# A change to a kernel

A Trainium2 kernel in raw Bass. Each change is traced through the code before it is run; then its result is given, and at the end why.

## The inputs

From the reference program:

~~~python
D_MODEL = 1024
BATCH = 1
SEQ = 256
DEPTH = 1
GROUP_HEADS = 4
HEAD_DIM = 64
GROUP_WIDTH = GROUP_HEADS * HEAD_DIM
N_GROUPS = 4
D_MIX = N_GROUPS * GROUP_WIDTH
IN_SIZES = (GROUP_WIDTH, GROUP_WIDTH, GROUP_WIDTH, GROUP_WIDTH, GROUP_HEADS, GROUP_HEADS, GROUP_WIDTH, GROUP_WIDTH, GROUP_WIDTH, GROUP_WIDTH, GROUP_WIDTH, GROUP_WIDTH, GROUP_WIDTH, GROUP_WIDTH, GROUP_WIDTH, GROUP_WIDTH)
N_IN = sum(IN_SIZES)
MLSTM_F_OFFSET = 4 * GROUP_WIDTH + GROUP_HEADS
MLSTM_CHUNK = 64
HGRN_CHUNK = 64
SCONV_WIDTH = 3
MOBA_BLOCK = 256
MOBA_TOPK = 3
MOBA_QCHUNK = 32
REL_BUCKETS = 32
REL_MAX_DIST = 128
N_MEM = 256
CROSS_HEADS = 4
CROSS_HEAD_DIM = 128
CROSS_WIDTH = CROSS_HEADS * CROSS_HEAD_DIM
D_FF = 2816
FFN_CONV_WIDTH = 3
RMS_EPS = 1e-6
NEG_BIG = -1e30
FOX_HEADS = 8
NSA_HEADS = 8
NSA_GROUPS = 2
NSA_HPG = NSA_HEADS // NSA_GROUPS
BRANCH_WIDTH = 512
N_BRANCH = 2
N_NSA_BRANCH = 3
ROPE_DIM = HEAD_DIM // 4
ROPE_THETA = 500000.0
Q_BLOCK = 128
CMP_LEN = 32
def setup_inputs(seed=0):
    out = dict(first_inputs(seed))
    for name, value in second_inputs(seed + 1).items():
        if name != "x":
            out[name + "_2"] = value
    return out
def setup_inputs(seed=0):
    import zlib
    import numpy as np
    out = dict(_drawn_inputs(seed))
    spreads = {}
    factors = {'mlstm_norm': 3.443,
     'hgrn_norm': 3.324,
     'ffn_conv_b': 8.0,
     'norm_mix_2': 8.0,
     'fox_f_bias_2': 64.0,
     'nsa_cmp_pos_2': 8.0,
     'norm_ffn_2': 8.0,
     'peer_u_2': 2.932,
     'norm_final_2': 8.122}
    for name, (base, spread) in spreads.items():
        noise = np.random.default_rng([zlib.crc32(name.encode()), seed]).standard_normal(out[name].shape)
        drawn = base * np.exp(spread * noise) if base else spread * noise
        out[name] = jnp.asarray(drawn.astype(out[name].dtype))
    for name, factor in factors.items():
        out[name] = (out[name] * factor).astype(out[name].dtype)
    return out
~~~

## The kernel

This version passes the check below. Parts that the changes do not touch are left out, as marked.

~~~python
from contextlib import ExitStack
import numpy as np
import concourse.bass as bass
from concourse import mybir
P = 128
T = 256
NT = T // P
DM = 1024
KC = DM // P
PC = 1024
NR = 4
NB = 4
HD = 64
EPS = 1e-6
# ... lines 15 to 17 left out
NCMP = 15
# ... lines 19 to 24 left out
U32 = mybir.dt.uint32
ALU = mybir.AluOpType
ACT = mybir.ActivationFunctionType
AX = mybir.AxisListType
GW = 256
O_MQ, O_MK, O_MV, O_MO = 0, GW, 2 * GW, 3 * GW
O_GI, O_GF = 4 * GW, 4 * GW + 4
O_C = 4 * GW + 8
O_CB, O_CC, O_CH, O_AQ, O_AK, O_AV, O_HQ, O_HF, O_HI, O_HG = (O_C + k * GW for k in range(10))
T1 = [("hf", O_HF), ("hq", O_HQ), ("mq", O_MQ), ("mk", O_MK), ("aq", O_AQ), ("ak", O_AK),
      ("cb", O_CB), ("cc", O_CC), ("ch", O_CH)]
R1 = [("mv", O_MV), ("hi", O_HI), ("av", O_AV), ("mo", O_MO), ("hg", O_HG)]
# ... lines 37 to 50 left out
COLS = {}
# ... lines 52 to 94 left out
ATT1 = att_units("moba")
ATT2 = att_units("cross")
ATT3 = att_units("fox") + att_units("cmp") + att_units("slc") + att_units("win")
UNITS = ATT1 + ATT2 + ATT3
HALF_AT = [22 * k // 14 for k in range(14)]
def merge_halves(i):
    return [(1 + k // 2, k % 2) for k, step in enumerate(HALF_AT) if step == i]
# ... lines 102 to 108 stand in the diff
    n = {}
    def job(name, sem):
        n[sem] = n.get(sem, 0) + 1
        out.append((name, sem, n[sem]))
    def attention(units, u0):
# ... lines 114 to 119 stand in the diff
                job(("pv", u0 + i - 2), "att_out")
    def norm(k):
        for c in range(4):
            job(("xn", k, c), "xT_ready")
# ... lines 124 to 151 stand in the diff
        job(("cq", i), "cq_copied")
    attention(ATT2, len(ATT1))
    job(("coT", 0), "coT_ready")
    job(("coT", 1), "coT_ready")
    norm(3)
    for f in range(FC):
        job(("up", f), "ffn_hidden")
    norm(4)
# ... lines 160 to 191 left out
JOBS = jobs()
JOB = {name: n for n, (name, _, _) in enumerate(JOBS)}
def build(nc, a):
    with ExitStack() as ctx:
        sems = {}
        def S(name):
            if name not in sems:
                sems[name] = ctx.enter_context(nc.semaphore(name))
            return sems[name]
        BASE = -(-nc.sbuf_base // 32) * 32
        def sb(name, at, n, dt=F32):
            return nc.alloc_sbuf_tensor_at("sb_" + name, [P, n], dt, offset=BASE + 4 * at)[:]
        small = sb("small", 0, 160)
# ... lines 205 to 207 left out
        at = 160 + wide
# ... lines 209 to 214 left out
        XH = sb("XH", at, KC * T, F32R).rearrange("p (c t) -> p c t", c=KC)
        XL = sb("XL", at + KC * T, KC * T, F32R).rearrange("p (c t) -> p c t", c=KC)
# ... lines 217 to 233 left out
        def K(name, lo=0, n=None):
            at, w = CONST[name]
            if at < 256:
                return fixc[:, at + lo:at + (w if n is None else lo + n)]
            at -= 256
            return const[:, at + lo:at + (w if n is None else lo + n)]
        def C(name, lo=0, n=1):
            at, _ = COLS[name]
            return cols[:, at + lo:at + lo + n]
        ident = K("ident")
# ... lines 244 to 257 left out
        yc = pl.take(2 * T).rearrange("p (c t) -> p c t", c=2)
        grow = pl.take(16).rearrange("p (t n) -> p t n", t=NT)
        t1 = pl.take(18 * T).rearrange("p (k t) -> p k t", k=18)
        TT = {name: t1[:, 2 * i:2 * i + 2, :] for i, (name, _) in enumerate(T1)}
        v1 = pl.take(NT * 4 * 65).rearrange("p (t h d) -> p t h d", t=NT, h=4)
        r1 = pl.take(4 * NT * GW).rearrange("p (k t n) -> p k t n", k=4, t=NT)
        RR = {"hi": r1[:, 0], "av": r1[:, 1], "mo": r1[:, 2], "hg": r1[:, 3]}
        rows1 = pl.take(7 * GW)
# ... lines 266 to 268 left out
        ckT = pl.take(4 * T).rearrange("p (k t) -> p k t", k=4)
        cv = pl.take(NT * 512).rearrange("p (t n) -> p t n", t=NT)
        ya = pl.take(NT * GW).rearrange("p (t n) -> p t n", t=NT)
        gi = pl.take(8 * T).rearrange("p (k t) -> p k t", k=8)
        ml = att[:, 0:5 * 512].rearrange("p (k n) -> p k n", k=5)
        EW, WT = ml[:, 0:2], ml[:, 2:5]
        hm = pl.take(NT * GW).rearrange("p (t n) -> p t n", t=NT)
        ho = pl.take(NT * GW).rearrange("p (t n) -> p t n", t=NT)
        hgD = pl.take(1024).rearrange("p (b n) -> p b n", b=2)
        hgX = pl.take(1024).rearrange("p (b n) -> p b n", b=2)
        hgA = pl.take(3 * 512).rearrange("p (k h t) -> p k h t", k=3, h=4)
        hk = pl.take(512)
        memr = area[:, pl.at - NT * DM:pl.at].rearrange("p (t d) -> p t d", t=NT)
        pad = pl.take(2 * 258).rearrange("p (k t) -> p k t", k=2)
        oc = hgD
        relv = gain[:, 0:512]
# ... lines 285 to 302 left out
        cb = pl.take(6 * T).rearrange("p (k t) -> p k t", k=6)
# ... lines 304 to 329 left out
        ch, cl = (z.rearrange("p (r t) -> p r t", r=2) for z in split("coef", pl, 2 * T))
        pl = Place(free)
        hot = pl.take(2 * 2 * 4 * NKEY).rearrange("p (b s q n) -> p b s q n", b=2, s=2, q=4)
        hm3 = hm.rearrange("p t (h d) -> p t h d", h=4)
        relvec = nc.dram_tensor("relvec", [4, P, 512], F32).ap()
        xkeep = nc.dram_tensor("xkeep", [P, NT * DM], F32).ap()
# ... lines 336 to 342 stand in the diff
        rc = small[:, 108:124].rearrange("p (q t h) -> p q t h", q=2, t=2)
        den = small[:, 124:132]
        wsum, wrec, wneg = small[:, 134:142], small[:, 142:150], small[:, 150:158]
        zero = small[0:1, 158:159]
        bank_ready = [S(f"bank{b}_ready") for b in range(NB)]
        def got(eng, name):
            n = JOB[name]
            eng.wait_ge(bank_ready[n % NB], n // NB + 1)
            return ring[:, n % NB, :]
        def stepper(eng, chain):
            counts = {}
            def link(ins, name=chain):
                counts[name] = counts.get(name, 0) + 1
                ins.then_inc(S(name), 1)
                eng.wait_ge(S(name), counts[name])
# ... lines 358 to 361 left out
        def _(sp):
# ... lines 363 to 385 left out
        def _(pe):
            mm = nc.tensor.matmul
            def bank(name):
                n = JOB[name]
                if n >= NB:
                    _, sem, value = JOBS[n - NB]
                    pe.wait_ge(S(sem), value)
                return ring[:, n % NB, :]
            def done(ins, name):
                ins.then_inc(bank_ready[JOB[name] % NB], 1)
            fences = [0]
            def fence(ins):
                fences[0] += 1
                ins.then_inc(S("pe_fence"), 1)
                pe.wait_ge(S("pe_fence"), fences[0])
# ... lines 401 to 413 left out
            def norm_T(k):
                pe.wait_ge(S("xn_ready"), k + 1)
                for c in range(4):
                    b = bank(("xn", k, c)).rearrange("p (c t) -> p c t", c=2)
                    for ci in range(2):
                        for t in range(NT):
                            ins = nc.tensor.transpose(b[:, ci, t * P:(t + 1) * P],
                                                      xn[:, t, (2 * c + ci) * P:(2 * c + ci + 1) * P], ident)
                    done(ins, ("xn", k, c))
            def proj_T(name, key):
                b = bank(name).rearrange("p (k t) -> p k t", k=2)
                for k in range(2):
                    q, r = piece(key, k)
                    for c in range(KC):
                        ins = mm3(b[:, k, :], part(r, lambda z: z[:, c * P:(c + 1) * P]), (XH[:, c, :], XL[:, c, :]),
                                  c == 0, c == KC - 1, q if c == 0 else 0)
                done(ins, name)
            def proj_R(name, key):
                b = bank(name).rearrange("p (t n) -> p t n", t=2)
                (q0, r0), (q1, r1_) = piece(key, 0), piece(key, 1)
                for t in range(NT):
                    tok = slice(t * P, (t + 1) * P)
                    for c in range(KC):
                        k = c % 4
                        q = q0 if (t, c) == (0, 0) else q1 if (t, c) == (1, 4) else 0
                        ins = mm3(b[:, t, :], (XH[:, c, tok], XL[:, c, tok]),
                                  part(r0 if c < 4 else r1_, lambda z: z[:, k * 256:(k + 1) * 256]),
                                  c == 0, c == KC - 1, q)
                done(ins, name)
# ... lines 443 to 457 left out
            def merge_half(j, t):
# ... lines 459 to 461 left out
                tok = slice(t * P, (t + 1) * P)
# ... lines 463 to 471 left out
            def gate_rows(name, w, n):
                b = bank(name)[:, 0:2 * n].rearrange("p (t n) -> p t n", t=2)
                for t in range(NT):
                    for c in range(KC):
                        tok = slice(t * P, (t + 1) * P)
# ... lines 477 to 486 left out
            def score(u):
                kind, t, heads, n = UNITS[u]
# ... lines 489 to 492 left out
                tok = slice(t * P, (t + 1) * P)
# ... lines 494 to 517 left out
            def turn(u):
                kind, t, heads, n = UNITS[u]
# ... lines 520 to 525 left out
            def pv(u):
                kind, t, heads, n = UNITS[u]
# ... lines 528 to 532 left out
                for i, h in enumerate(heads):
                    for j in range(nk):
# ... lines 535 to 542 left out
                        else:
                            at = (0 if kind == "slc" else P) + (h // 4) * HD
                            v = vv[:, j, at:at + HD]
                        ins = mm(b[:, i * d:(i + 1) * d], attT[0:k, u % 2, (i * nk + j) * P:(i * nk + j + 1) * P], v,
                                 start=j == 0, stop=j == nk - 1)
                done(ins, ("pv", u))
            def attention(units, u0):
# ... lines 550 to 555 stand in the diff
                    if 1 <= i <= len(units):
                        turn(u0 + i - 1)
                    if i >= 2:
                        pv(u0 + i - 2)
            pe.wait_ge(S("ld_const"), 16)
            norm_T(0)
            pe.wait_ge(S("xT_ready"), 4)
            pe.wait_ge(S("gw_split"), 1)
            gw1 = tuple(z[:, 0:64].rearrange("p (c n) -> p c n", c=KC) for z in (gwh, gwl))
            gate_rows(("gate",), gw1, 8)
            pe.wait_ge(S("grow_copied"), 1)
            b = bank(("gateT",)).rearrange("p (k t) -> p k t", k=2)
            for k in range(2):
# ... lines 569 to 592 stand in the diff
                    ins = mm(b[:, i * n:(i + 1) * n], sel4[0:4, h, :], gi[0:4, 6, tok], start=True, stop=True)
                done(ins, ("mD", u))
                b = bank(("mQK", u))
                for i in EVEN_ODD[len(heads)]:
                    h = heads[i]
                    if i == 1:
                        fence(ins)
                    r = slice((h % 2) * HD, (h % 2) * HD + HD)
# ... lines 601 to 635 stand in the diff
                if h == 1:
                    fence(ins)
                r = slice((h % 2) * HD, (h % 2) * HD + HD)
                at = (h // 2) * T
# ... lines 640 to 645 stand in the diff
                for h in range(4):
                    o = b[:, h * HD:(h + 1) * HD]
                    ins = mm(o, hgA[:, t, h, :], RR["hi"][:, t, h * HD:(h + 1) * HD], start=True, stop=t == 0)
# ... lines 649 to 656 stand in the diff
            pe.wait_ge(S("conv_split"), 1)
            proj_acc(1, [("mix", i) for i in range(4)], X2)
            norm_T(2)
            pe.wait_ge(S("xT_ready"), 12)
            for i in range(2):
                proj_T(("cq", i), ("cq", i))
            pe.wait_ge(S("cq_copied"), 2)
            attention(ATT2, len(ATT1))
            pe.wait_ge(S("att_out"), len(ATT1) + len(ATT2))
# ... lines 666 to 670 left out
            pe.wait_ge(S("xT_ready"), 16)
# ... lines 672 to 676 left out
            pe.wait_ge(S("xT_ready"), 20)
# ... lines 678 to 724 left out
            pe.wait_ge(S("att_out"), len(UNITS))
# ... lines 726 to 737 left out
            pe.wait_ge(S("xT_ready"), 24)
# ... lines 739 to 777 left out
            for q in range(NB):
                _, sem, value = JOBS[n0 - NB + q]
                if sem != "pad_free":
                    pe.wait_ge(S(sem), value)
# ... lines 782 to 805 left out
            def spread(n, b, q, r, start=False, stop=False):
                pe.wait_ge(S("lo_ready"), q + 1)
                pe.wait_ge(S("ex_coef"), n + 3)
                for t in range(NT):
                    tok = slice(t * P, (t + 1) * P)
# ... lines 811 to 835 left out
        def _(act):
# ... lines 837 to 848 left out
            def round_piece(q, r):
# ... lines 850 to 852 left out
                A(hi[:, r, :], raw[:, r, :], ACT.Copy).then_inc(S("hi_ready"), 1)
            def feed(key):
                q = 2 * SLOT_AT[key] + 2
                for q in (q, q + 1):
                    if q < npiece:
                        round_piece(q, q % NR)
            def norm_T(k, g):
                for c in range(4):
                    b = got(act, ("xn", k, c)).rearrange("p (c t) -> p c t", c=2)
                    A(XH[:, 2 * c, :], b[:, 0, :], ACT.Copy, scale=C(g, 2 * c))
                    link(A(XH[:, 2 * c + 1, :], b[:, 1, :], ACT.Copy, scale=C(g, 2 * c + 1)), "xh_ready")
# ... lines 864 to 870 left out
            def copy_job(name, dst, sem, func=ACT.Copy):
                b = got(act, name)
                link(A(dst, b[:, 0:dst.free_size()] if dst.ndim == 2 else
                       b.rearrange("p (k t) -> p k t", k=2)[:, :, 0:dst.shape[2]], func), sem)
            def merge_copy(j):
                act.wait_ge(S("merge_done"), j + 1)
                link(A(mg[:, :, j // 4, (j % 4) * 256:(j % 4) * 256 + 256],
                       acc[:, j % 4 // 2, j % 2, :].rearrange("p (t n) -> p t n", t=2), ACT.Copy), "merge_gated")
            def attention(units, u0):
                for i in range(len(units) + 1):
                    if i < len(units):
                        u = u0 + i
                        kind, t, heads, n = UNITS[u]
                        act.wait_ge(S("att_max"), u + 1)
                        for k in range(len(heads)):
# ... lines 886 to 891 stand in the diff
                            feed(("merge", j))
                    if i >= 1:
                        u = u0 + i - 1
                        kind, t, heads, n = UNITS[u]
                        b = got(act, ("turn", u))
                        k = min(n, P)
                        m = len(heads) * n // k * P
# ... lines 899 to 904 left out
            act.dma_start(rows1, bass.AP(a["rows1"].tensor, 0, [[0, P], [1, 7 * GW]])).then_inc(S("ld_rows1"), 16)
# ... lines 906 to 916 left out
            norm_T(0, "g_mix")
# ... lines 918 to 920 left out
            link(A(grow, got(act, ("gate",))[:, 0:16].rearrange("p (t n) -> p t n", t=2), ACT.Copy), "grow_copied")
            b = got(act, ("gateT",)).rearrange("p (k t) -> p k t", k=2)
            link(A(gi[0:4, 0, :], b[0:4, 0, :], ACT.Identity, bias=C("bi")[0:4]))
            link(A(gi[0:4, 1, :], b[0:4, 1, :], ACT.Identity, bias=C("bf")[0:4]), "gates_copied")
# ... lines 925 to 972 stand in the diff
            acc_squares(1)
            root(3)
            squares(x, 0, 1)
            load_gain(1, gain)
            root(4)
            norm_T(2, "g_cross")
# ... lines 979 to 1087 left out
            with act.Fori(0, AHEAD_TABLE // 4) as i:
                for j in range(4):
                    round_ahead(ROUTES_AT[1] + j, i)
                    for q in (2 * j, 2 * j + 1):
                        g = 8 * i + q
                        act.wait_ge(S("hot_used"), g + 3)
                        A(table[:, bass.ds(4 * g, 4), :], ring[:, q % NB, :].rearrange("p (t n) -> p t n", t=4),
                          ACT.Copy).then_inc(S("tabled"), 1)
# ... lines 1096 to 1138 left out
        def _(dve):
            link = stepper(dve, "dve_step")
            V = nc.vector
            tt, ts, stt = V.tensor_tensor, V.tensor_scalar, V.scalar_tensor_tensor
# ... lines 1143 to 1150 left out
            def rest_norm(k, g):
                for c in range(4):
                    b = got(dve, ("xn", k, c)).rearrange("p (c t) -> p c t", c=2)
                    rest[0] += 1
                    dve.wait_ge(S("xh_ready"), rest[0])
                    for ci in range(2):
                        ins = stt(out=XL[:, 2 * c + ci, :], in0=b[:, ci, :], scalar=C(g, 2 * c + ci),
                                  in1=XH[:, 2 * c + ci, :].bitcast(F32), op0=ALU.mult, op1=ALU.subtract)
                    link(ins, "xT_ready")
            def rest_turned(name, c, sem):
# ... lines 1161 to 1163 left out
                link(tt(XL[:, c:c + 2, :], b, XH[:, c:c + 2, :].bitcast(F32), ALU.subtract), sem)
            rest = [0]
            def remainder(q, r):
                dve.wait_ge(S("hi_ready"), q + 1)
                tt(lo[:, r, :], raw[:, r, :], hi[:, r, :].bitcast(F32), ALU.subtract).then_inc(S("lo_ready"), 1)
            def feed(key):
                q = 2 * SLOT_AT[key] + 2
                remainder(q, q % NR)
                remainder(q + 1, (q + 1) % NR)
# ... lines 1173 to 1179 left out
            def attention(units, u0):
                for i in range(len(units) + 2):
                    if i < len(units):
                        u = u0 + i
                        kind, t, heads, n = UNITS[u]
# ... lines 1185 to 1190 left out
                        if kind == "moba":
                            bias = (rel0 if t == 0 else rel1)[:, heads[0]:heads[0] + m, :]
                        elif kind == "cmp":
                            bias = K("maskC", t * NCMP, NCMP).unsqueeze(1).to_broadcast([P, m, n])
                        else:
                            bias = K("maskR", t * 256, n).unsqueeze(1).to_broadcast([P, m, n])
                        if kind == "cross":
                            link(ts(o, b, scale, None, ALU.mult), "att_scaled")
# ... lines 1199 to 1204 stand in the diff
                    if i >= 2:
                        u = u0 + i - 2
                        kind, t, heads, n = UNITS[u]
                        m = len(heads)
                        d = P if kind == "cross" else HD
                        dve.wait_ge(S("att_exp"), u + 1)
                        link(V.reciprocal(ars[:, 0:m], asum[:, u % 4, 0:m]))
# ... lines 1212 to 1217 left out
                        b = got(dve, ("pv", u))[:, 0:m * d].rearrange("p (h d) -> p h d", h=m)
                        r = ars[:, 0:m].unsqueeze(2).to_broadcast([P, m, d])
                        at = slice(heads[0] * d, (heads[0] + m) * d)
                        dst = {"moba": ya, "cross": oc, "fox": ofox}.get(kind, onsa)[:, t, at]
                        dst3 = dst.rearrange("p (h d) -> p h d", h=m)
                        if kind in ("slc", "win"):
                            o = ott[:, 0:m * d]
                            link(tt(o.rearrange("p (h d) -> p h d", h=m), b, r, ALU.mult))
# ... lines 1226 to 1241 stand in the diff
            gw = cols[:, COLS["wg1"][0]:COLS["wg1"][0] + 320]
            link(tt(gwl, gw, gwh.bitcast(F32), ALU.subtract), "gw_split")
            inv_root(1, 0)
            normed(x)
            for q in range(2):
                remainder(q, q)
            rest_norm(0, "g_mix")
# ... lines 1249 to 1253 left out
            link(V.tensor_copy(sel4[0:4], ident[0:4, 0:4].unsqueeze(2).to_broadcast([4, 4, P])), "sel_ready")
# ... lines 1255 to 1258 left out
            link(ts(row[3], row[1], 0.0, None, ALU.min))
            link(tt(row[3], row[3], row[2], ALU.subtract))
            link(V.memset(row[7], 1.0))
            feed(("T1", 1))
            link(V.tensor_tensor_scan(row[4], row[7], row[3], 0.0, ALU.mult, ALU.add))
            link(tt(row[2], row[0], row[4], ALU.subtract))
            link(V.memset(row[7], 0.0))
            feed(("T1", 2))
# ... lines 1267 to 1274 stand in the diff
            link(tt(lbw[:, 6:8], lbw[:, 4:6], lbw[:, 4:6], ALU.subtract))
            link(ts(lbw[:, 0:2], lbw[:, 6:8], -1.0, 1.0, ALU.mult, ALU.add))
            dve.wait_ge(S("t1_copied"), 2)
            g = TT["hf"].rearrange("p c t -> p (c t)")
            hq = TT["hq"].rearrange("p c t -> p (c t)")
            for c in range(2):
# ... lines 1281 to 1329 stand in the diff
                    B = 2 ** lv
                    h = B // 2
                    Dv, gv = D.rearrange("p (n b) -> p n b", b=B), g.rearrange("p (n b) -> p n b", b=B)
                    mid = gv[:, :, h - 1:h].to_broadcast([P, 512 // B, h])
                    tt(Dv[:, :, 0:h], mid, gv[:, :, 0:h], ALU.subtract)
                    if lv <= 6:
                        link(tt(Dv[:, :, h:B], gv[:, :, h:B], mid, ALU.subtract), "hg_d")
                    else:
                        link(V.tensor_copy(Dv[:, :, h:B], gv[:, :, h:B]), "hg_d")
                else:
                    Dv, gv = (z.rearrange("p (c k t) -> p c k t", c=2, k=4) for z in (D, g))
                    last = [gv[:, :, k, 63:64].to_broadcast([P, 2, 64]) for k in range(4)]
                    tt(Dv[:, :, 1, :], last[1], gv[:, :, 1, :], ALU.subtract)
                    V.tensor_copy(Dv[:, :, 2, :], gv[:, :, 2, :])
# ... lines 1344 to 1380 stand in the diff
            post_norm(3, 1)
            inv_root(4, 0)
            normed(x)
            rest_norm(2, "g_cross")
            for i in range(2):
                feed(("cq", i))
            attention(ATT2, len(ATT1))
# ... lines 1388 to 1590 left out
            def coefficients(n, b):
# ... lines 1592 to 1595 left out
                V.tensor_copy(ch[:, b % 2, :], g).then_inc(S("ex_step"), 1)
                dve.wait_ge(S("ex_step"), 2 * n + 2)
                tt(cl[:, b % 2, :], g, ch[:, b % 2, :].bitcast(F32), ALU.subtract).then_inc(S("ex_coef"), 1)
# ... lines 1599 to 1633 left out
        at, w = CONST[name]
# ... lines 1635 to 1645 left out
    oh = np.zeros((33, 512), np.float32)
# ... lines 1647 to 1654 left out
    lv = np.zeros((P, 8, P), np.float32)
# ... lines 1656 to 1670 left out
    cq, sq = rope(np.arange(T))
# ... lines 1672 to 1680 left out
    cc, sc = rope(end)
# ... lines 1682 to 1704 left out
    def slot(key):
        v = slot_rows(key)
        return blocks(v) if key[0] in ("T1", "ck", "cq", "up", "fq", "fk", "nq", "kk", "kc", "vc", "pq") else v
    def slot_rows(key):
        kind, i = key[0], (key[1] if len(key) > 1 else 0)
        s = span(256 * i)
        if kind in ("T1", "R1"):
            return chunked(w1, span((T1 if kind == "T1" else R1)[i][1]))
        if kind in ("ck", "cv", "cq"):
# ... lines 1714 to 1722 left out
        if kind in ("fq", "fk", "fv"):
# ... lines 1724 to 1728 left out
        if kind in ("kc", "vc"):
# ... lines 1730 to 1751 left out
        at, w = COLS[name]
# ... lines 1753 to 1771 left out
    rows1 = np.concatenate([b[o:o + GW] for _, o in R1] + [f["mlstm_norm"][0], f["hgrn_norm"][0]])
# ... lines 1773 to 1786 left out
~~~

## The check

Each version is built for the chip and then run in the instruction-level simulator with its race detector on. The run must end, and the outputs must be finite and agree with the reference within bounds. A version can fail by a data race, a semaphore race, a deadlock, NaN or inf, wrong values, a read of memory that it has not written, or a refusal by the build. The simulator fills memory that was never written with NaN and refuses most reads of bytes that still belong to an earlier tile. The race detector takes semaphore waits and drains, with what follows from them, as order. Queue order serves between TensorE's matmuls and transposes, except in the row-tile case below; on another engine it does not order a compute instruction's write after an earlier compute instruction's read, whatever the distance. It also counts as data races, when nothing orders them, two engines on one PSUM bank and 32-partition quadrant, reads included; two matmuls from different row tiles of one tiling mode into one bank and quadrant; and two Pool instructions in which different Q7 cores both read or both write the same 16 partitions, the cores being counted from each operand's start partition. A wait on an engine's compute instruction covers its earlier compute instructions. Most reads of SBUF or PSUM bytes last written under another tensor's name are refused, padding included.

## Change 1, to the kernel above

~~~diff
--- before.py
+++ after.py
@@ -102,7 +102,9 @@
 def merge_feeds(i):
     return [1 + k // 2 for k, step in enumerate(HALF_AT) if k % 2 and max(step, HALF_AT[k - 1] + 1) == i]
 LV = 8
-MEM_AT = {1: ("ck", 0), 2: ("ck", 1), 3: ("cv", 0), 4: ("cv", 1)}
+MEM = [("ck", 0), ("ck", 1), ("cv", 0), ("cv", 1)]
+IN1 = [("T1", i) for i in range(len(T1))] + [("R1", i) for i in range(len(R1))]
+Y_ORDER = (0, 2, 1)
 EVEN_ODD = {2: (0, 1), 4: (0, 2, 1, 3)}
 def jobs():
     out = []
@@ -114,6 +116,8 @@
         for i in range(len(units) + 2):
             if i < len(units):
                 job(("score", u0 + i), "att_scaled")
+            if u0 == 0 and i < len(MEM):
+                job(MEM[i], "ckv_copied")
             if 1 <= i <= len(units):
                 job(("turn", u0 + i - 1), "att_turned")
             if i >= 2:
@@ -124,28 +128,37 @@
     norm(0)
     job(("gate",), "grow_copied")
     job(("gateT",), "gates_copied")
-    for i in range(len(T1)):
-        job(("T1", i), "t1_copied")
-    for i in range(len(R1)):
-        job(("R1", i), "r1_copied")
-    norm(1)
+    def slot(k):
+        job(IN1[k], "t1_copied" if IN1[k][0] == "T1" else "r1_copied")
+    def level(lv):
+        for t in range(NT):
+            job(("hG", lv, t), "hg_kept")
+    slot(0)
+    slot(1)
     job(("bias",), "relvec_copied")
+    slot(2)
+    slot(3)
+    level(0)
+    for k in range(4, 11):
+        slot(k)
+        level(k - 3)
+    slot(11)
+    job(("hOff",), "hg_off")
     job(("mgT",), "mgT_copied")
-    for u in range(3):
+    job(("mD", 0), "ml_arg")
+    job(("mQK", 0), "ml_w")
+    slot(12)
+    for u in (1, 2):
         job(("mD", u), "ml_arg")
         job(("mQK", u), "ml_w")
+    slot(13)
+    norm(1)
     for t in range(NT):
         job(("mO", t), "ml_h")
-    for lv in range(LV):
-        for t in range(NT):
-            job(("hG", lv, t), "hg_kept")
-        if lv in MEM_AT:
-            job(MEM_AT[lv], "ckv_copied")
-    job(("hOff",), "hg_off")
     for t in range(NT):
         job(("hO", t), "hg_out")
     attention(ATT1, 0)
-    for i in range(3):
+    for i in Y_ORDER:
         job(("yT", i), "yT_ready")
     norm(2)
     for i in range(2):
@@ -336,7 +349,7 @@
         ahead = nc.dram_tensor("ahead", [AHEAD, P, T], F32).ap()
         ss, ms, rms, rstd = small[:, 0:4], small[:, 4:6], small[:, 6:8], small[:, 8:10]
         lbw = small[:, 10:18]
-        hnm, hnr = small[:, 18:26], small[:, 26:34]
+        hnm, hnr = (small[:, 18:26], small[:, 134:142]), (small[:, 26:34], small[:, 142:150])
         amx = small[:, 36:68].rearrange("p (b n) -> p b n", b=4)
         asum = small[:, 68:100].rearrange("p (b n) -> p b n", b=4)
         ars = small[:, 100:108]
@@ -550,6 +563,8 @@
                 for i in range(len(units) + 2):
                     if i < len(units):
                         score(u0 + i)
+                    if units is ATT1 and i < len(MEM):
+                        (proj_T if MEM[i][0] == "ck" else proj_R)(MEM[i], MEM[i])
                     if units is ATT3:
                         for j, t in merge_halves(i):
                             merge_half(j, t)
@@ -569,24 +584,26 @@
                 for t in range(NT):
                     ins = nc.tensor.transpose(b[0:4, k, t * P:(t + 1) * P], grow[:, t, 4 * k:4 * k + 4], ident)
             done(ins, ("gateT",))
-            for i in range(len(T1)):
-                proj_T(("T1", i), ("T1", i))
-            for i in range(len(R1)):
-                proj_R(("R1", i), ("R1", i))
-            norm_T(1)
-            pe.wait_ge(S("rel_ready"), 1)
-            done(mm(bank(("bias",))[0:4, :], C("rel", 0, 4)[0:33], K("oh")[0:33], start=True, stop=True), ("bias",))
-            pe.wait_ge(S("ml_rows"), 1)
-            pe.wait_ge(S("ml_em"), 1)
-            b = bank(("mgT",))
-            for q in range(2):
+            def input_slot(n):
+                (proj_T if IN1[n][0] == "T1" else proj_R)(IN1[n], IN1[n])
+            def level(lv):
+                pe.wait_ge(S("hg_x"), lv + 1)
                 for t in range(NT):
-                    i = 2 * q + t
-                    ins = nc.tensor.transpose(b[:, 4 * i:4 * i + 4], gi[0:4, 2 + q, t * P:(t + 1) * P], ident[0:4, 0:4])
-            done(ins, ("mgT",))
+                    b = bank(("hG", lv, t))
+                    for h in EVEN_ODD[4]:
+                        if h == 1:
+                            fence(ins)
+                        r = slice((h % 2) * HD, (h % 2) * HD + HD)
+                        at = (h // 2) * T + t * P
+                        if lv == 0:
+                            ks, qs = hk[r, at:at + P], TT["hq"][r, h // 2, t * P:(t + 1) * P]
+                        else:
+                            ks = qs = hgX[r, lv % 2, at:at + P]
+                        ins = mm(b[:, h * P:(h + 1) * P], ks, qs, start=True, stop=True)
+                    done(ins, ("hG", lv, t))
             ML = [(0, [0, 1], slice(0, T)), (0, [2, 3], slice(0, T)), (1, [0, 1, 2, 3], slice(P, T))]
-            pe.wait_ge(S("sel_ready"), 1)
-            for u, (s, heads, tok) in enumerate(ML):
+            def mlstm_unit(u):
+                s, heads, tok = ML[u]
                 n = tok.stop - tok.start
                 b = bank(("mD", u))
                 for i, h in enumerate(heads):
@@ -601,35 +618,17 @@
                     ins = mm(b[:, i * n:(i + 1) * n], TT["mk"][r, h // 2, s * P:(s + 1) * P], TT["mq"][r, h // 2, tok],
                              start=True, stop=True)
                 done(ins, ("mQK", u))
-            pe.wait_ge(S("ml_w"), 3)
-            pe.wait_ge(S("r1_copied"), 1)
-            for t in range(NT):
-                b = bank(("mO", t))
-                for h in range(4):
-                    o = b[:, h * 65:(h + 1) * 65]
-                    w0 = WT[:, h // 2, (h % 2) * T + t * P:(h % 2) * T + (t + 1) * P]
-                    ins = mm(o, w0, v1[:, 0, h, :], start=True, stop=t == 0)
-                    if t:
-                        ins = mm(o, WT[:, 2, h * P:(h + 1) * P], v1[:, 1, h, :], start=False, stop=True)
-                done(ins, ("mO", t))
-            for lv in range(LV):
-                pe.wait_ge(S("hg_x"), lv + 1)
-                for t in range(NT):
-                    b = bank(("hG", lv, t))
-                    for h in EVEN_ODD[4]:
-                        if h == 1:
-                            fence(ins)
-                        r = slice((h % 2) * HD, (h % 2) * HD + HD)
-                        at = (h // 2) * T + t * P
-                        if lv == 0:
-                            ks, qs = hk[r, at:at + P], TT["hq"][r, h // 2, t * P:(t + 1) * P]
-                        else:
-                            ks = qs = hgX[r, lv % 2, at:at + P]
-                        ins = mm(b[:, h * P:(h + 1) * P], ks, qs, start=True, stop=True)
-                    done(ins, ("hG", lv, t))
-                if lv in MEM_AT:
-                    pe.wait_ge(S("xT_ready"), 8)
-                    (proj_T if MEM_AT[lv][0] == "ck" else proj_R)(MEM_AT[lv], MEM_AT[lv])
+            input_slot(0)
+            input_slot(1)
+            pe.wait_ge(S("rel_ready"), 1)
+            done(mm(bank(("bias",))[0:4, :], C("rel", 0, 4)[0:33], K("oh")[0:33], start=True, stop=True), ("bias",))
+            input_slot(2)
+            input_slot(3)
+            level(0)
+            for n in range(4, 11):
+                input_slot(n)
+                level(n - 3)
+            input_slot(11)
             pe.wait_ge(S("hg_x"), LV + 1)
             b = bank(("hOff",))
             for h in EVEN_ODD[4]:
@@ -640,6 +639,33 @@
                 ins = mm(b[:, h * P:(h + 1) * P], hgX[r, LV % 2, at:at + P], hgX[r, LV % 2, at + P:at + T],
                          start=True, stop=True)
             done(ins, ("hOff",))
+            pe.wait_ge(S("ml_rows"), 1)
+            pe.wait_ge(S("ml_em"), 1)
+            b = bank(("mgT",))
+            for q in range(2):
+                for t in range(NT):
+                    i = 2 * q + t
+                    ins = nc.tensor.transpose(b[:, 4 * i:4 * i + 4], gi[0:4, 2 + q, t * P:(t + 1) * P], ident[0:4, 0:4])
+            done(ins, ("mgT",))
+            pe.wait_ge(S("sel_ready"), 1)
+            pe.wait_ge(S("t1_copied"), len(T1))
+            mlstm_unit(0)
+            input_slot(12)
+            mlstm_unit(1)
+            mlstm_unit(2)
+            input_slot(13)
+            norm_T(1)
+            pe.wait_ge(S("ml_w"), 3)
+            pe.wait_ge(S("r1_copied"), 3)
+            for t in range(NT):
+                b = bank(("mO", t))
+                for h in range(4):
+                    o = b[:, h * 65:(h + 1) * 65]
+                    w0 = WT[:, h // 2, (h % 2) * T + t * P:(h % 2) * T + (t + 1) * P]
+                    ins = mm(o, w0, v1[:, 0, h, :], start=True, stop=t == 0)
+                    if t:
+                        ins = mm(o, WT[:, 2, h * P:(h + 1) * P], v1[:, 1, h, :], start=False, stop=True)
+                done(ins, ("mO", t))
             pe.wait_ge(S("hg_off"), 1)
             for t in range(NT):
                 b = bank(("hO", t))
@@ -649,8 +675,10 @@
                     if t:
                         ins = mm(o, hgA[:, 2, h, :], RR["hi"][:, 0, h * HD:(h + 1) * HD], start=False, stop=True)
                 done(ins, ("hO", t))
+            pe.wait_ge(S("xT_ready"), 8)
             attention(ATT1, 0)
-            for i, (src, sem, v) in enumerate(((hm, "hn_done", 1), (ya, "att_out", len(ATT1)), (ho, "hn_done", 2))):
+            for i in Y_ORDER:
+                src, sem, v = ((hm, "hn_done", 1), (ya, "att_out", len(ATT1)), (ho, "hn_done", 2))[i]
                 pe.wait_ge(S(sem), v)
                 rows_to_T(("yT", i), src, 0)
             pe.wait_ge(S("yT_ready"), 3)
@@ -886,6 +914,11 @@
                             ins = A(attP[:, u % 2, k * n:(k + 1) * n], attS[:, u % 2, k * n:(k + 1) * n], ACT.Exp,
                                     bias=amx[:, u % 4, k:k + 1], accum_out=asum[:, u % 4, k:k + 1])
                         link(ins, "att_exp")
+                    if units is ATT1:
+                        kind, k = name = MEM[i]
+                        feed(name)
+                        copy_job(name, ckT[:, 2 * k:2 * k + 2, :] if kind == "ck" else cv[:, :, 256 * k:256 * k + 256],
+                                 "ckv_copied")
                     halves = merge_halves(i) if units is ATT3 else []
                     for j, t in halves:
                         if t == 0:
@@ -925,48 +958,61 @@
             link(A(gi[0:4, 2, :], gi[0:4, 1, :], ACT.Abs))
             link(A(gi[0:4, 2, :], gi[0:4, 2, :], ACT.Exp, scale=-1.0))
             link(A(gi[0:4, 2, :], gi[0:4, 2, :], ACT.Ln, bias=1.0), "ml_ln")
-            for i, (name, _) in enumerate(T1):
-                feed(("T1", i))
+            def input_copy(i):
+                name = T1[i][0]
                 b = got(act, ("T1", i)).rearrange("p (k t) -> p k t", k=2)
                 func = {"hf": ACT.Sigmoid, "hq": ACT.Silu}.get(name, ACT.Identity)
                 A(TT[name][:, 0, :], b[:, 0, :], func, bias=C("b1", 2 * i))
                 link(A(TT[name][:, 1, :], b[:, 1, :], func, bias=C("b1", 2 * i + 1)), "t1_copied")
+            def level_exp(lv):
+                act.wait_ge(S("hg_d"), lv)
+                link(A(hgD[:, lv % 2, :], hgD[:, lv % 2, :], ACT.Exp), "hg_e")
+            def mlstm_exp(u):
+                act.wait_ge(S("ml_arg"), u + 1)
+                link(A(EW[:, u % 2, :], EW[:, u % 2, :], ACT.Exp), "ml_exp")
+            feed(IN1[0])
+            input_copy(0)
+            feed(IN1[1])
+            input_copy(1)
             act.wait_ge(S("lb_shift"), 1)
             link(A(lbw[:, 2:4], lbw[:, 0:2], ACT.Exp), "lb_exp")
+            link(A(relv[0:4, :], got(act, ("bias",))[0:4, :], ACT.Copy), "relvec_copied")
+            act.dma_start(relvec, relv[0:4, :].unsqueeze(1).to_broadcast([4, P, 512])).then_inc(S("relvec_out"), 16)
+            feed(IN1[2])
             act.wait_ge(S("hg_f"), 1)
             link(A(hgX[:, 1, :], hgX[:, 0, :], ACT.Ln), "hg_ln")
+            input_copy(2)
+            feed(IN1[3])
             act.wait_ge(S("ml_rows"), 1)
             link(A(gi[0:4, 3, :], gi[0:4, 7, :], ACT.Exp, scale=-1.0), "ml_em")
-            for i in range(len(R1)):
-                feed(("R1", i))
-            norm_T(1, "g_mem")
-            link(A(relv[0:4, :], got(act, ("bias",))[0:4, :], ACT.Copy), "relvec_copied")
-            act.dma_start(relvec, relv[0:4, :].unsqueeze(1).to_broadcast([4, P, 512])).then_inc(S("relvec_out"), 16)
+            level_exp(1)
+            input_copy(3)
+            for n in range(4, 11):
+                feed(IN1[n])
+                level_exp(n - 2)
+                if n < len(T1):
+                    input_copy(n)
+            feed(IN1[11])
             act.wait_ge(S("relvec_out"), 16)
             for h in range(4):
                 for tt, tile_, n in ((0, rel0, 128), (1, rel1, 256)):
                     act.dma_start(tile_[:, h, :], bass.AP(relvec.tensor, h * P * 512 + 255 - tt * P, [[511, P], [1, n]])
                                   ).then_inc(S("ld_rel"), 16)
             load_gain(0, gain)
+            feed(IN1[12])
+            mlstm_exp(0)
+            mlstm_exp(1)
+            mlstm_exp(2)
+            feed(IN1[13])
+            norm_T(1, "g_mem")
             act.wait_ge(S("r1_copied"), 5)
             link(A(RR["mo"], RR["mo"], ACT.Sigmoid))
             link(A(RR["hg"], RR["hg"], ACT.Silu), "gates_ready")
-            for u in range(3):
-                act.wait_ge(S("ml_arg"), u + 1)
-                link(A(EW[:, u % 2, :], EW[:, u % 2, :], ACT.Exp), "ml_exp")
-            for lv in range(1, LV + 1):
-                act.wait_ge(S("hg_d"), lv)
-                link(A(hgD[:, lv % 2, :], hgD[:, lv % 2, :], ACT.Exp), "hg_e")
-                if lv - 2 in MEM_AT:
-                    kind, i = name = MEM_AT[lv - 2]
-                    feed(name)
-                    copy_job(name, ckT[:, 2 * i:2 * i + 2, :] if kind == "ck" else cv[:, :, 256 * i:256 * i + 256],
-                             "ckv_copied")
             for k in range(2):
                 act.wait_ge(S("hn_ms"), k + 1)
-                link(A(hnr, hnm, ACT.Sqrt), "hn_rt")
+                link(A(hnr[k], hnm[k], ACT.Sqrt), "hn_rt")
             attention(ATT1, 0)
-            for i in range(3):
+            for i in Y_ORDER:
                 turned(("yT", i), (0, 4, 6)[i])
             for i in range(4):
                 feed(("mix", i))
@@ -1199,6 +1245,13 @@
                         else:
                             link(stt(out=o, in0=b, scalar=scale, in1=bias, op0=ALU.mult, op1=ALU.add), "att_scaled")
                         link(V.tensor_reduce(amx[:, u % 4, 0:m], o, AX.X, ALU.max, negate=True), "att_max")
+                    if units is ATT1:
+                        if i < len(MEM):
+                            feed(MEM[i])
+                        if i == 0:
+                            head_norm(0, hm, rows1[:, 5 * GW:6 * GW], RR["mo"])
+                        if i == 1:
+                            head_norm(1, ho, rows1[:, 6 * GW:7 * GW], RR["hg"])
                     if units is ATT3:
                         for j in merge_feeds(i):
                             feed(("merge", j))
@@ -1226,16 +1279,19 @@
                             link(tt(dst, dst, o, ALU.add), "att_out")
                         else:
                             link(tt(dst3, b, r, ALU.mult), "att_out")
-            def head_norm(k, src, g, gates):
+            def head_sums(k, src):
                 s8 = src.rearrange("p t (h d) -> p (t h) d", h=4)
                 sq = tmp[:, 0:512].rearrange("p (k d) -> p k d", k=8)
                 link(tt(sq, s8, s8, ALU.mult))
-                link(V.tensor_reduce(hnm, sq, AX.X, ALU.add))
-                link(ts(hnm, hnm, 1.0 / HD, EPS, ALU.mult, ALU.add), "hn_ms")
-                dve.wait_ge(S("hn_rt"), k)
-                link(V.reciprocal(hnm, hnr))
-                link(tt(s8, s8, hnm.unsqueeze(2).to_broadcast([P, 8, HD]), ALU.mult))
+                link(V.tensor_reduce(hnm[k], sq, AX.X, ALU.add))
+                link(ts(hnm[k], hnm[k], 1.0 / HD, EPS, ALU.mult, ALU.add), "hn_ms")
+            def head_norm(k, src, g, gates):
+                s8 = src.rearrange("p t (h d) -> p (t h) d", h=4)
+                dve.wait_ge(S("hn_rt"), k + 1)
+                link(V.reciprocal(hnm[k], hnr[k]))
+                link(tt(s8, s8, hnm[k].unsqueeze(2).to_broadcast([P, 8, HD]), ALU.mult))
                 link(tt(src, src, g.unsqueeze(1).to_broadcast([P, NT, GW]), ALU.mult))
+                dve.wait_ge(S("gates_ready"), 1)
                 link(tt(src, src, gates, ALU.mult), "hn_done")
             dve.wait_ge(S("ld_cols"), 16)
             dve.wait_ge(S("gwh_ready"), 1)
@@ -1267,8 +1323,6 @@
             link(V.tensor_tensor_scan(row[5], row[7], row[2], 0.0, ALU.max, ALU.max))
             link(ts(row[6], row[5], -1.0, None, ALU.mult))
             link(tt(row[7], row[4], row[5], ALU.add), "ml_rows")
-            for i in range(3, len(T1)):
-                feed(("T1", i))
             dve.wait_ge(S("lb_exp"), 1)
             link(V.reciprocal(lbw[:, 4:6], lbw[:, 2:4]))
             link(tt(lbw[:, 4:6], lbw[:, 4:6], lbw[:, 2:4], ALU.mult))
@@ -1281,49 +1335,6 @@
                 link(ts(TT["hf"][:, c, :], TT["hf"][:, c, :], lbw[:, c:c + 1], lbw[:, 6 + c:7 + c], ALU.mult, ALU.add))
             link(ts(hgX[:, 0, :], g, 1e-18, None, ALU.max), "hg_f")
             link(ts(hk, g, -1.0, 1.0, ALU.mult, ALU.add), "hg_x")
-            dve.wait_ge(S("hg_ln"), 1)
-            link(V.tensor_tensor_scan(g, K("reset"), hgX[:, 1, :], 0.0, ALU.mult, ALU.add))
-            dve.wait_ge(S("t1_copied"), 9)
-            link(V.memset(pad[:, :, 0:2], 0.0))
-            link(tt(pad[:, :, 2:258], TT["cc"], TT["ch"], ALU.mult))
-            for c in range(2):
-                o = yc[:, c, :]
-                link(ts(o, pad[:, c, 0:256], C("sconv", c), None, ALU.mult))
-                link(stt(out=o, in0=pad[:, c, 1:257], scalar=C("sconv", 2 + c), in1=o, op0=ALU.mult, op1=ALU.add))
-                link(stt(out=o, in0=pad[:, c, 2:258], scalar=C("sconv", 4 + c), in1=o, op0=ALU.mult, op1=ALU.add))
-            link(tt(yc, yc, TT["cb"], ALU.mult), "dve_step")
-            dve.wait_ge(S("ld_rows1"), 16)
-            link(V.memset(v1[:, :, :, 64:65], 1.0))
-            for i, (name, _) in enumerate(R1):
-                feed(("R1", i))
-                b = got(dve, ("R1", i)).rearrange("p (t n) -> p t n", t=2)
-                bias = rows1[:, i * GW:(i + 1) * GW]
-                if name == "mv":
-                    for t in range(NT):
-                        ins = tt(v1[:, t, :, 0:HD], b[:, t, :].rearrange("p (h d) -> p h d", h=4),
-                                 bias.rearrange("p (h d) -> p h d", h=4), ALU.add)
-                        link(ins, "r1_copied" if t else "dve_step")
-                else:
-                    link(tt(RR[name], b, bias.unsqueeze(1).to_broadcast([P, NT, GW]), ALU.add), "r1_copied")
-            rest_norm(1, "g_mem")
-            link(V.tensor_copy(rc.rearrange("p q t h -> p (q t h)"), got(dve, ("mgT",))[:, 0:16]), "mgT_copied")
-            ML = [(0, [0, 1], T), (0, [2, 3], T), (1, [0, 1, 2, 3], P)]
-            for u, (s, heads, n) in enumerate(ML):
-                b = got(dve, ("mD", u))
-                for i, h in enumerate(heads):
-                    ins = stt(out=EW[:, u % 2, i * n:(i + 1) * n], in0=b[:, i * n:(i + 1) * n], scalar=rc[:, 0, s, h:h + 1],
-                              in1=K("maskT", 0, n), op0=ALU.add, op1=ALU.add)
-                link(ins, "ml_arg")
-                dve.wait_ge(S("ml_exp"), u + 1)
-                link(stt(out=WT[:, u, :], in0=got(dve, ("mQK", u)), scalar=HD ** -0.5, in1=EW[:, u % 2, :],
-                         op0=ALU.mult, op1=ALU.mult), "ml_w")
-            for t in range(NT):
-                b = got(dve, ("mO", t))[:, 0:260].rearrange("p (h d) -> p h d", h=4)
-                link(stt(out=den[:, 0:4], in0=b[:, :, 64], scalar=-1.0, in1=rc[:, 1, t, :], op0=ALU.mult, op1=ALU.max))
-                link(tt(den[:, 0:4], b[:, :, 64], den[:, 0:4], ALU.max))
-                link(V.reciprocal(den[:, 4:8], den[:, 0:4]))
-                link(tt(hm3[:, t], b[:, :, 0:HD], den[:, 4:8].unsqueeze(2).to_broadcast([P, 4, HD]), ALU.mult), "ml_h")
-            link(V.memset(hgA[:, 0:2], 0.0))
             def exponents(lv):
                 D = hgD[:, lv % 2, :]
                 if lv <= 7:
@@ -1344,37 +1355,96 @@
                     tt(Dv[:, :, 3, :], gv[:, :, 3, :], last[2], ALU.add)
                     link(tt(Dv[:, :, 0, :], last[0], gv[:, :, 0, :], ALU.subtract))
                     link(tt(Dv[:, :, 0, :], Dv[:, :, 0, :], last[1], ALU.add), "hg_d")
-            exponents(1)
-            for lv in range(1, LV + 1):
-                if lv < LV:
-                    exponents(lv + 1)
+            def scaled(lv):
                 B = 2 ** lv
                 h = B // 2
                 D, X, kv, qv = (z.rearrange("p (n b) -> p n b", b=B) for z in
                                 (hgD[:, lv % 2, :], hgX[:, lv % 2, :], hk, hq))
                 dve.wait_ge(S("hg_e"), lv)
-                if lv == 1:
-                    dve.wait_ge(S("hg_ln"), 1)
                 tt(X[:, :, 0:h], D[:, :, 0:h], kv[:, :, 0:h], ALU.mult)
                 link(tt(X[:, :, h:B], D[:, :, h:B], qv[:, :, h:B], ALU.mult), "hg_x")
-                if lv - 2 in MEM_AT:
-                    feed(MEM_AT[lv - 2])
+            def kept(lv):
                 for t in range(NT):
-                    b = got(dve, ("hG", lv - 1, t)).rearrange("p (h t) -> p h t", h=4)
-                    mask = K("lvl", (lv - 1) * P, P).bitcast(U32).unsqueeze(1).to_broadcast([P, 4, P])
+                    b = got(dve, ("hG", lv, t)).rearrange("p (h t) -> p h t", h=4)
+                    mask = K("lvl", lv * P, P).bitcast(U32).unsqueeze(1).to_broadcast([P, 4, P])
                     link(V.copy_predicated(hgA[:, t], mask, b), "hg_kept")
-            got(dve, ("cv", 1))
-            link(V.tensor_copy(XH[:, 2:4, :], yc))
+            def row_copy(i):
+                name = R1[i][0]
+                b = got(dve, ("R1", i)).rearrange("p (t n) -> p t n", t=2)
+                bias = rows1[:, i * GW:(i + 1) * GW]
+                if name == "mv":
+                    for t in range(NT):
+                        ins = tt(v1[:, t, :, 0:HD], b[:, t, :].rearrange("p (h d) -> p h d", h=4),
+                                 bias.rearrange("p (h d) -> p h d", h=4), ALU.add)
+                        link(ins, "r1_copied" if t else "dve_step")
+                else:
+                    link(tt(RR[name], b, bias.unsqueeze(1).to_broadcast([P, NT, GW]), ALU.add), "r1_copied")
+            feed(IN1[3])
+            dve.wait_ge(S("hg_ln"), 1)
+            link(V.tensor_tensor_scan(g, K("reset"), hgX[:, 1, :], 0.0, ALU.mult, ALU.add))
+            exponents(1)
+            link(V.memset(hgA[:, 0:2], 0.0))
+            link(V.memset(v1[:, :, :, 64:65], 1.0))
+            dve.wait_ge(S("ld_rows1"), 16)
+            for n in range(4, 12):
+                kept(n - 4)
+                if n < 11:
+                    exponents(n - 2)
+                scaled(n - 3)
+                feed(IN1[n])
+                if n >= 10:
+                    row_copy(n - 10)
             link(V.tensor_copy(hgA[:, 2], got(dve, ("hOff",)).rearrange("p (h t) -> p h t", h=4)), "hg_off")
+            link(V.tensor_copy(rc.rearrange("p q t h -> p (q t h)"), got(dve, ("mgT",))[:, 0:16]), "mgT_copied")
+            ML = [(0, [0, 1], T), (0, [2, 3], T), (1, [0, 1, 2, 3], P)]
+            def mlstm_arg(u):
+                s, heads, n = ML[u]
+                b = got(dve, ("mD", u))
+                for i, h in enumerate(heads):
+                    ins = stt(out=EW[:, u % 2, i * n:(i + 1) * n], in0=b[:, i * n:(i + 1) * n], scalar=rc[:, 0, s, h:h + 1],
+                              in1=K("maskT", 0, n), op0=ALU.add, op1=ALU.add)
+                link(ins, "ml_arg")
+            def mlstm_weight(u):
+                dve.wait_ge(S("ml_exp"), u + 1)
+                link(stt(out=WT[:, u, :], in0=got(dve, ("mQK", u)), scalar=HD ** -0.5, in1=EW[:, u % 2, :],
+                         op0=ALU.mult, op1=ALU.mult), "ml_w")
+            mlstm_arg(0)
+            row_copy(2)
+            feed(IN1[12])
+            mlstm_weight(0)
+            dve.wait_ge(S("t1_copied"), 9)
+            link(V.memset(pad[:, :, 0:2], 0.0))
+            link(tt(pad[:, :, 2:258], TT["cc"], TT["ch"], ALU.mult))
+            for c in range(2):
+                o = yc[:, c, :]
+                link(ts(o, pad[:, c, 0:256], C("sconv", c), None, ALU.mult))
+                link(stt(out=o, in0=pad[:, c, 1:257], scalar=C("sconv", 2 + c), in1=o, op0=ALU.mult, op1=ALU.add))
+                link(stt(out=o, in0=pad[:, c, 2:258], scalar=C("sconv", 4 + c), in1=o, op0=ALU.mult, op1=ALU.add))
+            link(tt(yc, yc, TT["cb"], ALU.mult), "dve_step")
+            row_copy(3)
+            mlstm_arg(1)
+            mlstm_arg(2)
+            mlstm_weight(1)
+            mlstm_weight(2)
+            feed(IN1[13])
+            row_copy(4)
+            rest_norm(1, "g_mem")
+            for t in range(NT):
+                b = got(dve, ("mO", t))[:, 0:260].rearrange("p (h d) -> p h d", h=4)
+                link(stt(out=den[:, 0:4], in0=b[:, :, 64], scalar=-1.0, in1=rc[:, 1, t, :], op0=ALU.mult, op1=ALU.max))
+                link(tt(den[:, 0:4], b[:, :, 64], den[:, 0:4], ALU.max))
+                link(V.reciprocal(den[:, 4:8], den[:, 0:4]))
+                link(tt(hm3[:, t], b[:, :, 0:HD], den[:, 4:8].unsqueeze(2).to_broadcast([P, 4, HD]), ALU.mult), "ml_h")
+            head_sums(0, hm)
             for t in range(NT):
                 link(V.tensor_copy(ho[:, t, :], got(dve, ("hO", t))[:, 0:GW]), "hg_out")
-            link(tt(XL[:, 2:4, :], yc, XH[:, 2:4, :].bitcast(F32), ALU.subtract), "conv_split")
-            dve.wait_ge(S("gates_ready"), 1)
-            head_norm(1, hm, rows1[:, 5 * GW:6 * GW], RR["mo"])
-            head_norm(2, ho, rows1[:, 6 * GW:7 * GW], RR["hg"])
+            head_sums(1, ho)
             dve.wait_ge(S("ld_rel"), 16 * 8)
             attention(ATT1, 0)
-            for i in range(3):
+            got(dve, MEM[-1])
+            link(V.tensor_copy(XH[:, 2:4, :], yc))
+            link(tt(XL[:, 2:4, :], yc, XH[:, 2:4, :].bitcast(F32), ALU.subtract), "conv_split")
+            for i in Y_ORDER:
                 rest_turned(("yT", i), (0, 4, 6)[i], "yT_ready")
             for i in range(4):
                 feed(("mix", i))
~~~

### Trace

**Step 1, hunks in order.**
- Constants: `MEM`, `IN1`, `Y_ORDER` replace `MEM_AT`.
- `jobs()`: T1/R1 slots are interleaved with the `hG` levels. `bias` moves early, `norm(1)` goes after slot 13, MEM jobs go into attention, and yT order becomes 0,2,1. This touches the four ring banks and the release waits on them.
- `hnm`/`hnr` become pairs, the second at small 134:150.
- PE: attention projects MEM; `input_slot`, `level`, `mlstm_unit` are reordered; `r1_copied` wait is 3; `xT_ready` 8 is waited before attention.
- ACT: `input_copy`, `level_exp`, `mlstm_exp`; rel DMAs earlier; MEM feeds and copies in attention.
- DVE: `head_sums` splits from `head_norm`; `kept`, `scaled`, `row_copy`, `mlstm_arg`, `mlstm_weight`; the conv split follows attention.

**Step 2, job numbers.** norm0 0-3, gate 4, gateT 5, slot0 6, slot1 7, bias 8, slot2 9, slot3 10, hG0 11-12. Then slot4 13, hG1 14-15, and so on by threes: slot8 25, hG5 26-27, slot9 28, hG6 29-30, slot10 31, hG7 32-33. Then slot11 34, hOff 35, mgT 36, mD0 37, mQK0 38, slot12 39, mD1 40, mQK1 41, mD2 42, mQK2 43, slot13 44, norm1 45-48, mO 49-50, hO 51-52. PE issues exactly this order. The set of jobs is unchanged, so later bank parity is unchanged.

**Step 3, does the start deadlock?** PE bias needs job 4. ACT reaches the bias copy after `lb_shift`, whose increment is not printed; the printed DVE lines from `row[3]` onward lack it, so it lies in left-out lines ahead of them. DVE `feed(("T1", 2))` needs ACT's `feed(IN1[2])`, which stands before ACT's `hg_f` wait. DVE then gives `hg_f` and `hg_x` 1. ACT does Ln, `input_copy(2)`, `feed(IN1[3])`. DVE `feed(IN1[3])` follows and `exponents(1)` gives `hg_d` 1 for `level_exp(1)`. No cycle.

**Step 4, loop, n=4.** DVE `kept(0)` needs jobs 11 and 12, whose banks need `t1_copied` 2 and `relvec_copied`; both are earlier on ACT. `exponents(2)` comes before `scaled(1)`, which waits `hg_e` 1. ACT `feed(IN1[4])` needs only earlier PE slots, then `level_exp(2)` meets `hg_d` 2, then `input_copy(4)` meets job 13, whose bank needs `t1_copied` 3. The left-out waits of `round_piece` are taken as a wait for the piece four before.

**Step 5, n=7.** `kept(3)` needs jobs 20 and 21: job 20 needs job 16's `t1_copied` 6, job 21 needs job 17 kept at n=6. `exponents(5)` writes `hgD[1]`, last read by `scaled(3)` at n=6, which is linked. `scaled(4)` writes `hgX[0]`, last read by PE level 2, which `kept(3)`'s bank waits cover. The two-slot buffers hold.

**Step 6, last trips.** Job 32 needs slot9's `r1_copied` 1, given by `row_copy(0)` at the end of n=10. Before it in n=10 DVE needs jobs 29 and 30 (which need jobs 25 and 26), `hg_e` 7 from ACT n=9, and feed 10. None needs job 32. At n=11 `kept(7)` sees jobs 32-33, `scaled(8)` sees `hg_e` 8, and `row_copy(1)` frees job 35's bank. `hg_x` totals 1+8=9, equal to `LV + 1`.

**Step 7, mLSTM part.** mQK0 (38) needs `r1_copied` 3: DVE does `mlstm_arg(0)` then `row_copy(2)`, and job 37 precedes 38. mD2 (42) needs `ml_w` 1; ACT's `mlstm_exp(0)` follows only feed 12, which DVE's feed 12 matches before `mlstm_weight(0)`. mQK2 (43) needs `r1_copied` 4, and `row_copy(3)` precedes `mlstm_arg(1)`. `mlstm_arg(2)` reuses `EW[0]` after `mlstm_weight(0)` was linked. ACT's feed 13 needs `ml_arg` 3 first, and DVE gives it before its own feed 13. Slot 13 on PE uses pieces from feed 12, so nothing circles.

**Step 8, are XH/XL overwritten while slot 13 reads them?** ACT `norm_T(1)` starts at `got` of job 45, a PE transpose after slot 13; matmuls complete in program order, so the bank wait covers the reads. DVE waits for the same bank and `xh_ready`, which also keeps the two readers apart on that bank.

**Step 9, aliases.** `memr` covers exactly the 2048 columns of `hgA` and `hk`. The `hgA` memset moved early, yet still follows the unchanged `hk` write into the same `memr`. Who fills `xn` the second time is left out. `relv` is gain 0:512, and `load_gain(0, gain)` still follows the `relvec_out` wait. The placement of `rel0`/`rel1` is left out; their DMAs now precede `norm_T(1)`, and the printed lines show no overlap.

**Step 10, row tiles.** Inside `level` and the mQK loop the fence at 1 stands after `ins` is assigned (order 0,2,1,3, or 0,1 with two heads), so row tile 64 starts only once row tile 0 is done. The local `ins` in each new function is always set first.

**Step 11, does ACT's unguarded `MEM[i]` overrun?** It runs for `len(units) + 1` trips. The body of `att_units` is left out; one bank holds 512 columns, so four heads at 128 and two pairs at 256 suggest three units, hence i=0..3, which fits. DVE and PE guard with `i < len(MEM)`.

**Step 12, attention with three units.** score0 53, ck0 54, score1 55, ck1 56, turn0 57, score2 58, cv0 59, turn1 60, pv0 61, cv1 62, turn2 63, pv1 64, pv2 65. ck1 needs `hg_out` 2. turn0 needs `att_scaled` 1. score2 needs `ckv_copied` 1, on ACT at i=0. Weights for cv1 come from feed(cv0), done on DVE at i=2 before it waits for pv0. pv0 needs turn1, whose bank needs `ckv_copied` 2. cv1 needs `att_scaled` 3. PE, ACT and DVE agree in order.

**Step 13, head norm.** `head_sums` increments `hn_ms` 1 and 2; ACT answers with `hn_rt` 1 and 2 before its attention, needing no job after hO. `head_norm(k)` waits `hn_rt` k+1 and `gates_ready`. Separate `hnm[k]` keeps k=0's value. `hnm[1]` shares bytes with `wsum`, whose only named uses come later. Each `hn_done` value is waited by the matching yT.

**Step 14, conv split.** `got(dve, MEM[-1])` covers cv1, the last PE reader of XH/XL before yT, and DVE writes chunks 2:4 while ACT writes 0, 6 and 4 pairs. PE waits `conv_split` before mix. In `Y_ORDER` jobs, PE, ACT and DVE match.

**Step 15, weighing.** No fault was found. The riskiest new access is the bank of hG7 released by `row_copy(0)`, closed by `if n >= 10: row_copy(n - 10)`. Remaining doubt lies in `rel0`/`rel1` placement and the unit count. The forecast is a pass.

Verdict before the run: it passes the check (chance of passing: 82 in 100).

### Result

The version passed the check. It also gave the right result on a Trainium2 chip.

## Why change 1 passed

A near version deadlocked:

~~~text
DeadlockException: Deadlock detected!
simulate(): machine quiescent with 17 timeline(s) still parked — deadlock:
  Core 0: ACT waits for PE, PE waits for DVE, DVE waits for ACT.
  The program has branches, so an instruction said to be still to come may never run.
  Core 0: ACT is stuck at I-6718 (Activation, kernel.py:881): piece_free (Sem121) is 23 and must be >= 24. PE I-956 (Matmult, kernel.py:419) would add 1, but comes 3 instructions after I-950, where PE is stuck; 205 more instructions would add to it.
[cut]
~~~

From that version to this one:

~~~diff
--- before.py
+++ after.py
@@ -1410,6 +1410,6 @@
                          op0=ALU.mult, op1=ALU.mult), "ml_w")
             mlstm_arg(0)
+            row_copy(2)
             feed(IN1[12])
-            row_copy(2)
             mlstm_weight(0)
             dve.wait_ge(S("t1_copied"), 9)
~~~

The tightest place is the mLSTM stretch. PE job `("mQK", 0)` is number 38 and takes the bank of job 34, the slot `IN1[11]`, whose release is `r1_copied` 3. Only `row_copy(2)` gives that value.

On DVE, `feed(IN1[12])` waits `hi_ready` for pieces that ACT rounds in its own `feed(IN1[12])`. ACT in turn waits `piece_free`, which PE matmuls raise. With `row_copy(2)` ahead of the feed, DVE frees the bank first, PE goes on through mQK0 and slot 12, and the pieces come free.

The near version put the feed first. Its message gives the ring: "ACT waits for PE, PE waits for DVE, DVE waits for ACT", with `piece_free` 23 where 24 is needed. The likely parking places are ACT in `feed(IN1[12])`, DVE in the same feed, and PE at the bank wait of mQK0; the message shows only ACT's wait on `piece_free` and names no feed and no job. The code that raises `piece_free` is left out, so its exact lag is not shown, though the missing increment stands only 3 instructions past the stuck PE.

The deciding rule comes from the code: `bank` waits for the release of the job NB = 4 earlier. The message confirms the cycle.

The trace in hindsight. The forecast was right. Step 7 decided it: "mQK0 (38) needs `r1_copied` 3: DVE does `mlstm_arg(0)` then `row_copy(2)`". Recounted, job 34 is slot 11 with release 3, which matches. The step did not spell out that `row_copy(2)` must precede `feed(IN1[12])`, the very order whose reversal deadlocked, and step 15 ranked hG7's bank as riskiest instead.

One clause of step 4 does not hold: "ACT `feed(IN1[4])` needs only earlier PE slots". In the near version ACT waited for an increment of `piece_free` that a PE matmul after the stall would give, although slot 11 stands before mQK0. With the `q` arguments in `proj_T` and `proj_R`, this indicates that the last piece of a slot is freed by the first matmul of the next slot, so the second piece of `feed(IN1[n])` needs slot n to have begun. The order of step 4 still closes no cycle, since slot 4 needs nothing that ACT gives after that feed. Step 4 assumed the waits of `round_piece`, step 3 placed `lb_shift` in left-out lines, steps 9 and 11 rested on left-out placement and unit count. The pass settles those doubts as far as the simulator's check reaches; the chip run also gave the right result.

To carry over. When bank-releasing copies and piece feeds are reordered across engines, check that each copy whose release the next PE job needs stands before any feed whose pieces can only be freed by PE work after that job.
